# A change to a kernel

A Trainium2 kernel in raw Bass. Each change is traced through the code before it is run; then its result is given, and at the end why.

## The inputs

From the reference program:

~~~python
D_MODEL = 2048
BATCH = 1
SEQ = 256
DEPTH = 2
DEC_BATCH = 1
DEC_SEQ = 64
PAST_LEN = 128
CHUNK = 64
N_META = 16
ROPE_THETA = 10000.0
EPS = 1e-6
Q_BLOCK = 128
N_AB = (DEPTH + 1) // 2
N_CD = DEPTH // 2
A_HEADS = 8
A_KV_HEADS = 2
A_HEAD_DIM = D_MODEL // 2 // A_HEADS
IDX_HEADS = 16
IDX_DIM = 64
TOPK_MAX = 256
B_HEADS = 8
B_Q_RANK = D_MODEL // 4
B_KV_RANK = D_MODEL // 8
B_NOPE = 128
B_ROPE = 64
B_V = D_MODEL // 2 // B_HEADS
C_WIDTH = D_MODEL // 2
C_BLOCKS = 8
C_BLOCK = C_WIDTH // C_BLOCKS
CONV_W = 4
RG_C = 8.0
D_HEADS = 4
D_KDIM = D_MODEL // 2 // D_HEADS
D_VDIM = 256
D_FF = 4 * D_MODEL
AB_SPLITS = [A_HEADS * A_HEAD_DIM, A_KV_HEADS * A_HEAD_DIM, A_KV_HEADS * A_HEAD_DIM,
             IDX_HEADS * IDX_DIM, IDX_DIM, IDX_HEADS, B_Q_RANK, B_KV_RANK, B_ROPE]
AB_IN = sum(AB_SPLITS)
AB_OUT = A_HEADS * A_HEAD_DIM + B_HEADS * B_V
CD_SPLITS = [C_WIDTH, C_WIDTH, D_HEADS * D_KDIM, D_HEADS * D_KDIM, D_HEADS * D_VDIM, D_HEADS * D_VDIM]
~~~

The reference program's inputs, by name, type and shape:

~~~text
x_prompt: float32 [1, 256, 2048]
x_sample: float32 [1, 64, 2048]
cache_a_k: float32 [1, 1, 128, 2, 128]
cache_a_v: float32 [1, 1, 128, 2, 128]
cache_a_kidx: float32 [1, 1, 128, 64]
cache_b_latent: float32 [1, 1, 128, 256]
cache_b_krope: float32 [1, 1, 128, 64]
state_c_conv: float32 [1, 1, 3, 1024]
state_c_h: float32 [1, 1, 1024]
state_d_s: float32 [1, 1, 4, 256, 256]
meta_tokens: float32 [16, 2048]
norm_mix: float32 [2, 2048]
norm_mlp: float32 [2, 2048]
ab_w_in: float32 [1, 2048, 3472]
ab_w_out: float32 [1, 2048, 2048]
a_q_norm: float32 [1, 128]
a_k_norm: float32 [1, 128]
b_q_lat_norm: float32 [1, 512]
b_w_uq: float32 [1, 512, 1536]
b_kv_lat_norm: float32 [1, 256]
b_w_ukv: float32 [1, 256, 2048]
b_qn_norm: float32 [1, 128]
b_qr_norm: float32 [1, 64]
b_kn_norm: float32 [1, 128]
b_kr_norm: float32 [1, 64]
cd_w_in: float32 [1, 2048, 6144]
cd_w_out: float32 [1, 2048, 2048]
c_conv_w: float32 [1, 4, 1024]
c_conv_b: float32 [1, 1024]
c_gate_a_w: float32 [1, 8, 128, 128]
c_gate_a_b: float32 [1, 1024]
c_gate_x_w: float32 [1, 8, 128, 128]
c_gate_x_b: float32 [1, 1024]
c_lambda: float32 [1, 1024]
d_out_norm: float32 [1, 256]
mlp_w_up: float32 [2, 2048, 8192]
mlp_w_down: float32 [2, 8192, 2048]
~~~

## The kernel

This version passes the check below. Parts that the changes do not touch are left out, as marked.

~~~python
from contextlib import ExitStack
import numpy as np
import concourse.bass as bass
from concourse import mybir
F32 = mybir.dt.float32
F32R = mybir.dt.float32r
ACT = mybir.ActivationFunctionType
ALU = mybir.AluOpType
P = 128
D = 2048
KT = D // P
NS_TOK, NMETA, SEQ = 64, 16, 256
TP = NMETA + SEQ
T = NS_TOK + TP
PAST = 128
KEYS = PAST + T
CHUNK = 64
EPS = 1e-6
# ... lines 19 to 22 left out
U_UQ = U_ABIN + CU * N_ABIN
U_KN = U_UQ + 6
# ... lines 25 to 39 left out
KA, KK, WI, QI, CKV, VA, CQ, QA = 0, 2, 3, 4, 12, 14, 16, 20
CX, CG, DK, DQ, DV, DG = 0, 8, 16, 24, 32, 40
# ... lines 42 to 44 left out
SEG = [0, 208, 416, 752]
# ... lines 46 to 48 left out
TOPK_S, TOPK_P = (PAST + NS_TOK) // 4, SEQ // 4
NEG, TAKEN = -1e30, -3e38
GAIN = {}
_n = 0
# ... lines 53 to 59 stand in the diff
GAMMA = [1.0 - 2.0 ** (-5.0 - h) for h in range(4)]
def at(i, per, c):
    if i is None:
        return c
    return i * per + c
class Chain:
    def __init__(self, eng, sem):
        self.eng, self.sem, self.n = eng, sem, 0
    def mark(self, ins):
        ins.then_inc(self.sem, 1)
        self.n += 1
        return self.n
    def need(self, n):
        self.eng.wait_ge(self.sem, n)
    def link(self, ins):
        self.need(self.mark(ins))
def build(nc, x_in, wstream, gains_in, cst_in, tabs_in, adm_in, ret_in, decq_in,
# ... lines 77 to 79 left out
    with ctx:
        def sem(name):
            return ctx.enter_context(nc.semaphore(name))
        base, end = 16512, 229344
        cur = [base]
        def keep(name, shape, dt=F32):
# ... lines 86 to 89 left out
        def place(name, shape, offset, dt=F32):
            size = int(np.prod(shape[1:])) * 4
            assert offset % 32 == 0 and offset + size <= end, (name, offset, size, end)
            return nc.alloc_sbuf_tensor_at(name, shape, dt, offset=offset)
        TB = T * 4
# ... lines 95 to 100 left out
        tab = keep("tab", [P, 4, T])
        rstd = keep("rstd", [P, T])
        gains = keep("gains", [P, NGAIN])
# ... lines 104 to 112 left out
        ident, swap, ones, pairs = (cst[:, i, :] for i in range(4))
        decq = place("decq", [P, 4, NS_TOK], tab_at + 2 * TB)
        A = cur[0]
        xh = place("xh", [P, KT, T], A, F32R)
# ... lines 117 to 126 stand in the diff
        kn = place("kn", [P, 8, KEYS], B + 12 * TB)
        C = B + 28 * TB
        kpad = place("kpad", [P, 4, KEYS], C)
        C2 = C + 4 * KEYS * 4
        adm = place("adm", [P, SEG[3]], C2)
# ... lines 132 to 141 stand in the diff
        rb4 = place("rb4", [P, 4, T], W + 3 * SEG[3] * 4)
        sqm = place("sqm", [P, 4, T], W + 3 * SEG[3] * 4)
        sdr = place("sdr", [P, T], W + 3 * SEG[3] * 4 + 4 * TB)
# ... lines 145 to 147 left out
        V = W + 9 * 1024 + 4096 + 3072
        kA = place("kA", [P, 2, KEYS], V)
        kk = place("kk", [P, KEYS], V + 2 * KEYS * 4)
        vA = place("vA", [P, 4, 256], V + 3 * KEYS * 4)
# ... lines 152 to 157 stand in the diff
        mt2 = place("mt2", [P, 4, T], B + 36 * TB)
        ssq = place("ssq", [P, 4, T], W)
        sst = place("sst", [P, 4, T], W + 4 * TB)
# ... lines 161 to 183 left out
        PS = ctx.enter_context(nc.psum_tensor("PS", [P, 8, 512], F32))
        def gcol(name, i=0, rows=slice(0, P)):
            c = GAIN[name] + i
            return gains[rows, c:c + 1]
        stage_full = [sem(f"stage_full{i}") for i in range(NR)]
        hi_ready = sem("hi_ready")
        lo_ready = sem("lo_ready")
        unit_done = sem("unit_done")
        evac = sem("evac")
        const_in = sem("const_in")
        x_in_s = sem("x_in_s")
        past_in = sem("past_in")
        pad_zero = sem("pad_zero")
        xh_ready, xl_ready = sem("xh_ready"), sem("xl_ready")
# ... lines 198 to 216 stand in the diff
        sc_psum, smax, p_ready, pn_ready = sem("sc_psum"), sem("smax"), sem("p_ready"), sem("pn_ready")
# ... lines 218 to 249 left out
        X_FINAL = [0, G_MLP0, G_CDIN, G_MLP1]
# ... lines 251 to 271 stand in the diff
            for s in range(NR):
                sp.dma_start(stage[:, s, :], wstream[s]).then_inc(stage_full[s], 16)
            with sp.Fori(1, N_UNITS // NR) as i:
                for s in range(NR):
                    sp.wait_ge(lo_ready, i * NR + (s + 1 - NR))
                    sp.dma_start(stage[:, s, :], wstream[i * NR + s]).then_inc(stage_full[s], 16)
            for u in range(N_UNITS // NR * NR, N_UNITS):
                sp.wait_ge(lo_ready, u - NR + 1)
                sp.dma_start(stage[:, u % NR, :], wstream[u]).then_inc(stage_full[u % NR], 16)
        @block.scalar
        def _(act):
            ch = Chain(act, achain)
            def split(u, i=None, per=0):
                s = u % NR
                act.wait_ge(stage_full[s], at(i, 16 * per // NR, 16 * (u // NR + 1)))
                if u >= NR:
                    act.wait_ge(unit_done, at(i, per, u - NR + 1))
                act.activation(w_hi[:, s, :], stage[:, s, :], ACT.Copy).then_inc(hi_ready, 1)
# ... lines 290 to 294 left out
            def norm_prep(n):
                if n == 0:
                    act.wait_ge(x_in_s, 16)
                    act.wait_ge(const_in, 48)
                else:
                    act.wait_ge(evac, X_FINAL[n])
                for t in range(KT):
                    act.activation(xh[:, t, :], x[:, t, :], ACT.Copy,
                                   scale=gcol("norm", 16 * n + t)).then_inc(xh_ready, 1)
            def rms(n):
                def f():
                    act.wait_ge(ssum_done, n + 1)
# ... lines 307 to 329 stand in the diff
                        g = g0 + s
# ... lines 331 to 336 left out
                    if 2 <= s < 10:
# ... lines 338 to 341 left out
                        act.activation(pta[:, g % 2], PS[:, 4, :].rearrange("p (a b) -> p a b", a=4),
                                       ACT.Copy).then_inc(pta_ready, 1)
# ... lines 344 to 380 left out
            act.dma_start(kk[:, 0:PAST], past_kk).then_inc(past_in, 16)
            act.dma_start(vA[:, 0, :], past_v).then_inc(past_in, 16)
            act.dma_start(lat[:, :, 0:PAST], past_lat).then_inc(past_in, 16)
# ... lines 384 to 389 left out
            act.activation(spt[:, 1, :], spt[:, 0, :], ACT.Exp, scale=-1.0).then_inc(sp_exp, 1)
            def ab_piece(g, j):
                if g == 1:
                    if j == 4:
# ... lines 394 to 404 stand in the diff
                    if (g, j) == (gc, k + 4):
                        for h in (2 * n, 2 * n + 1):
# ... lines 407 to 410 left out
                            act.activation(rt[:, h % 2, 0:416], PS[:, b, 0:416], ACT.Relu, scale=1.0 / 32)
                            act.activation(rt[:, h % 2, 416:752], PS[:, b + 1, 0:336], ACT.Relu,
# ... lines 413 to 419 stand in the diff
                    act.activation(sdm[:, 0, :], PS[:, 7, 0:T], ACT.Sqrt, scale=1.0 / 256,
                                   bias=gcol("eps")).then_inc(latsd, 1)
                    act.wait_ge(va_psum, 1)
                    act.activation(vA[:, 2:4, :], PS[:, 5, :].rearrange("p (a b) -> p a b", a=2), ACT.Copy)
                    act.activation(vA[0:80, 1, :], PS[0:80, 6, 0:256], ACT.Copy).then_inc(tok_copied, 1)
                if g == 5 and j == 4:
                    act.wait_ge(evac, 5)
                    act.activation(sqm[:], zt[:, CQ:CQ + 4, :], ACT.Square).then_inc(latsq, 1)
                if g == 5 and j == 6:
                    act.wait_ge(latms, 2)
                    act.activation(sdm[:, 1, :], PS[:, 0, 0:T], ACT.Sqrt, scale=1.0 / 512,
                                   bias=gcol("eps")).then_inc(latsd, 1)
                if (g, j) in ((6, 4), (7, 3)):
                    if g == 6:
# ... lines 434 to 439 stand in the diff
                                   bias=gcol("eps", rows=slice(0, 8))).then_inc(qa_sd, 1)
            for g in range(N_ABIN):
                for j in range(NR, CU + NR):
                    split(U_ABIN + CU * g + j)
                    if g == 0 and j == NR + 5:
# ... lines 445 to 454 stand in the diff
                if k % 2:
                    c = k // 2
# ... lines 457 to 481 stand in the diff
                    step(U_ABOUT + CU * c, i, 2 * CU)
# ... lines 483 to 487 left out
            def gate_piece(c, j):
                g = c - 2
                if 0 <= g < 4:
                    if j == 4:
                        act.wait_ge(evac, G_CDIN + 1 + g // 2)
# ... lines 493 to 584 left out
        def _(dve):
            ch = Chain(dve, dchain)
            def split(u, i=None, per=0):
                s = u % NR
                dve.wait_ge(hi_ready, at(i, per, u + 1))
                dve.tensor_tensor(w_lo[:, s, :], stage[:, s, :], w_hi[:, s, :].bitcast(F32),
                                  ALU.subtract).then_inc(lo_ready, 1)
# ... lines 592 to 594 left out
            def norm_prep(n):
                if n:
                    dve.wait_ge(evac, X_FINAL[n])
                for t in range(KT):
                    dve.wait_ge(xh_ready, 16 * n + t + 1)
                    dve.scalar_tensor_tensor(xl[:, t, :], x[:, t, :], gcol("norm", 16 * n + t),
                                             xh[:, t, :].bitcast(F32), ALU.mult,
                                             ALU.subtract).then_inc(xl_ready, 1)
# ... lines 603 to 609 left out
            def take_scaled(u0, g, dst, i=None, su=0, sg=0):
                dve.wait_ge(unit_done, at(i, su, u0 + CU))
                dve.tensor_tensor(dst, banks(g), rstd4, ALU.mult).then_inc(evac, 1)
            def take_added(u0, g, dst, i=None, su=0, sg=0):
                dve.wait_ge(unit_done, at(i, su, u0 + CU))
# ... lines 615 to 653 stand in the diff
                        g = g0 + s
# ... lines 655 to 657 left out
                        for q in range(3):
                            src = PS[:, 2 * (g % 2) + q // 2, SEG[q] - 416 * (q // 2):SEG[q + 1] - 416 * (q // 2)]
# ... lines 660 to 722 left out
            ch.link(dve.tensor_scalar(z_, lam, -1.0, 0.0, ALU.mult, ALU.max))
            ch.link(dve.scalar_tensor_tensor(u_, u_, 2.0, z_, ALU.mult, ALU.add))
            dve.tensor_scalar(sp8[:, 0, :], u_, 8.0, None, ALU.mult).then_inc(sp_ready, 1)
# ... lines 726 to 731 stand in the diff
                    kA_, kk_ = kA[:, :, PAST:], kk[:, PAST:]
# ... lines 733 to 753 stand in the diff
                        dve.tensor_tensor(kk_, kk_, sdm[:, 0, :], ALU.mult).then_inc(k_turned, 1)
                if g in (2, 3):
# ... lines 756 to 767 stand in the diff
                            dve.wait_ge(tok_copied, 1)
                            dve.wait_ge(past_in, 80)
# ... lines 770 to 794 left out
                if g == 5 and j >= 4:
# ... lines 796 to 798 left out
                    rows = [q for q in range(3) if r < (TOPK_S if q == 0 else TOPK_P) // 8]
# ... lines 800 to 806 left out
                if g == 6 and j == 4:
                    ch.link(dve.tensor_scalar(biasA[:], acc[:], TAKEN / 2, NEG, ALU.is_gt, ALU.mult))
                    dve.tensor_tensor(biasA[:], biasA[:], adm[:], ALU.add).then_inc(bias_ready, 1)
# ... lines 810 to 828 stand in the diff
                    ab_piece(g, j)
# ... lines 830 to 848 stand in the diff
                    step(U_ABOUT + CU * c, i, 2 * CU)
# ... lines 850 to 973 left out
        def _(pe):
            def product(u, j, kt, rh, rl, first, last, bank0, m=4, i=None, su=0, width=T):
                s = u % NR
                for o in range(m):
                    c = 512 * j + P * o
                    wh, wl = w_hi[:, s, c:c + P], w_lo[:, s, c:c + P]
                    out = PS[:, bank0 + o, 0:width]
                    pe.matmul(out, wh, rh, start=first, stop=False)
                    pe.matmul(out, wh, rl, start=False, stop=False)
                    mm = pe.matmul(out, wl, rh, start=False, stop=last)
                return mm
            def chunk(u0, g, xh, xl, i=None, su=0, sg=0, need=None, hook=None):
                if g >= 2 or i is not None:
                    pe.wait_ge(evac, at(i, sg, g - 1))
                for k in range(CU):
# ... lines 989 to 995 left out
                    mm.then_inc(unit_done, 1)
# ... lines 997 to 1000 left out
            def sum_squares(n):
                def f(k=5):
# ... lines 1003 to 1005 left out
                    if n:
                        pe.wait_ge(evac, NORM_G[n])
                    for j in range(4):
# ... lines 1009 to 1032 stand in the diff
                        g = g0 + s
                        if s >= 2:
# ... lines 1035 to 1052 left out
                    if s >= 3:
# ... lines 1054 to 1059 left out
                        for q, (t0, t1_) in enumerate(QN):
                            out = PS[:, 6 + g % 2, t0:t1_]
                            n = t1_ - t0
                            full = {0: [(0, 0)], 1: [(1, 2)], 2: [(2, 2), (3, 3)]}[q]
                            pe.matmul(out, values(h, 1)[0:80], ptb[0:80, g % 2, q, 0:n], start=True,
                                      stop=False)
                            for a, (slot, k) in enumerate(full):
                                mm = pe.matmul(out, values(h, k), pta[:, g % 2, slot, 0:n], start=False,
                                               stop=a == len(full) - 1)
                        mm.then_inc(o_psum, 1)
            pe.wait_ge(const_in, 48)
# ... lines 1071 to 1078 stand in the diff
                    if (g, k) == (1, 1):
# ... lines 1080 to 1104 stand in the diff
                            pe.wait_ge(qi_turned, 2)
                            pe.wait_ge(kpad_ready, 1)
                        if n == 3:
                            pe.wait_ge(evac, 4)
# ... lines 1109 to 1130 left out
                    if (g, k) == (5, 1):
                        pe.wait_ge(evac, 5)
# ... lines 1133 to 1136 left out
                    if (g, k) in ((6, 1), (7, 0)):
                        pe.wait_ge(evac, g)
                        pe.wait_ge(qa_sq, g - 5)
                        for j in range(4):
# ... lines 1141 to 1163 stand in the diff
                    pe.wait_ge(latsd, 1)
# ... lines 1165 to 1172 left out
            pe.wait_ge(latl_ready, 1)
            pe.wait_ge(qa_turned, 1)
            for c in range(3):
                if c:
                    pe.wait_ge(qkv_evac, c)
                for k in range(2):
                    u = U_UQ + 2 * c + k
                    pe.wait_ge(lo_ready, u + 1)
                    for j in range(2):
                        kt = 2 * k + j
                        mm = product(u, j, kt, qlath[:, kt, :], qlatl[:, kt, :], kt == 0, kt == 3, 4)
# ... lines 1184 to 1216 stand in the diff
                                 stop=True)
# ... lines 1218 to 1344 left out
        def _(pool):
# ... lines 1346 to 1362 left out
            def send(dst, src):
                pool.dma_start(dst, src).then_inc(out_s, 16)
# ... lines 1365 to 1370 stand in the diff
            for slot, (src, dst) in enumerate(((0, 0), (0, 32), (32, 0), (32, 32))):
# ... lines 1372 to 1374 left out
            e.then_inc(kpad_ready, 1)
            send(k_out, kA[:, :, PAST:])
            send(kk_out, kk[:, PAST:])
            pool.wait_ge(evac, 4)
            send(v_out, zt[:, VA:VA + 2, :])
            pool.wait_ge(lat_ready, 1)
# ... lines 1381 to 1490 left out
    kdec = np.zeros((P, 4, 3), np.float32)
# ... lines 1492 to 1508 left out
def kernel(**inputs):
    import concourse.bacc as _bacc
    from concourse.bass_utils import run_bass_kernel_spmd as _run
    np_ = np
    a = {k: np_.asarray(v) for k, v in inputs.items()}
    f4 = np_.float32
    tabs, cst, adm, ret, kdec, decq = constants()
# ... lines 1516 to 1564 left out
    mkr = np_.zeros((P, 1), f4)
# ... lines 1566 to 1571 stand in the diff
        + [a["a_q_norm"][0][:, None], a["a_k_norm"][0][:, None], kkg, pair_rows(a["b_qr_norm"][0]),
           a["b_qn_norm"][0][:, None], a["b_kn_norm"][0][:, None], cols(a["b_q_lat_norm"][0]),
# ... lines 1574 to 1580 stand in the diff
    past_v = a["cache_a_v"][0, 0].reshape(PAST, 256)
    past_lat = a["cache_b_latent"][0, 0].T.reshape(2, P, PAST).transpose(1, 0, 2)
# ... lines 1583 to 1595 left out
    for name, shape in outs:
# ... lines 1597 to 1602 left out
    y, k, v, lat = rows(o["y"]), rows(o["k"]), rows(o["v"]), rows(o["lat"])
    kk = o["kk"].T
# ... lines 1605 to 1614 left out
    return tuple(np_.ascontiguousarray(z) for z in res)
~~~

## The check

Each version is built for the chip and then run in the instruction-level simulator with its race detector on. The run must end, and the outputs must be finite and agree with the reference within bounds. A version can fail by a data race, a semaphore race, a deadlock, NaN or inf, wrong values, a read of memory that it has not written, or a refusal by the build. The simulator fills memory that was never written with NaN and refuses most reads of bytes that still belong to an earlier tile.

## Change 1, to the kernel above

~~~diff
--- before.py
+++ after.py
@@ -53,7 +53,7 @@
 for _name, _w in (("norm", 64), ("aq", 1), ("ak", 1), ("kk", 1), ("qr", 1), ("qn", 1), ("kn", 1),
                   ("qlat", 4), ("kvlat", 2), ("conv_w", 32), ("conv_b", 8), ("ga_b", 8), ("gx_b", 8),
                   ("lam", 8), ("dn", 2), ("h0", 8), ("eps", 1), ("mkr", 1), ("mki", 1), ("kdec", 12),
-                  ("sel128", 15), ("sel64", 15)):
+                  ("sel128", 15), ("sel64", 15), ("selpair", 14)):
     GAIN[_name] = _n
     _n += _w
 NGAIN = _n
@@ -117,10 +117,14 @@
         xl = place("xl", [P, KT, T], A + KT * TB, F32R)
         moh = place("moh", [P, KT, T], A, F32R)
         mol = place("mol", [P, KT, T], A + KT * TB, F32R)
-        qlath = place("qlath", [P, 4, T], A + 8 * TB, F32R)
-        lath = place("lath", [P, 2, KEYS], A + 12 * TB, F32R)
-        qlatl = place("qlatl", [P, 4, T], A + 24 * TB, F32R)
-        latl = place("latl", [P, 2, KEYS], A + 28 * TB, F32R)
+        qlath = place("qlath", [P, 4, T], A, F32R)
+        qlatl = place("qlatl", [P, 4, T], A + KT * TB, F32R)
+        lath = place("lath", [P, 2, KEYS], A + 8 * TB, F32R)
+        latl = place("latl", [P, 2, KEYS], A + 8 * TB + 2 * KEYS * 4, F32R)
+        sdq = place("sdq", [P, 2, T], A + 14 * TB)
+        sqq = place("sqq", [P, 12, T], A + 20 * TB)
+        rbq = place("rbq", [P, 4, T], A + 24 * TB)
+        sdk = place("sdk", [P, KEYS], A + 28 * TB)
         B = A + 2 * KT * TB
         zt = place("zt", [P, 28, T], B)
         qb = place("qb", [P, 12, T], B)
@@ -132,10 +136,7 @@
         C3 = C2 + SEG[3] * 4
         lat = place("lat", [P, 2, KEYS], C3)
         W = C3 + 2 * KEYS * 4
-        sqb = place("sqb", [P, 2, KEYS], W)
-        sdb = place("sdb", [P, 2, KEYS], W + 2 * KEYS * 4)
-        ra = place("ra", [P, 2, T], W + 4 * KEYS * 4)
-        rb = place("rb", [P, 2, T], W + 4 * KEYS * 4 + 2 * TB)
+        sqk = place("sqk", [P, 2, 4, KEYS], W)
         acc = place("acc", [P, SEG[3]], W)
         rt = place("rt", [P, 2, SEG[3]], W + SEG[3] * 4)
         sq4 = place("sq4", [P, 4, T], W + SEG[3] * 4)
@@ -152,6 +153,7 @@
         biasA = place("biasA", [P, SEG[3]], V + 3 * KEYS * 4 + 4096)
         sdm = place("sdm", [P, 2, T], V + 3 * KEYS * 4 + 4096 + SEG[3] * 4)
         vB = place("vB", [P, 4, 1024], V)
+        pairrow = place("pairrow", [P, 4, P], V + 16384)
         hh = place("hh", [P, 16, T], B, F32R)
         hl = place("hl", [P, 16, T], B + 16 * TB, F32R)
         mt1 = place("mt1", [P, 4, T], B + 32 * TB)
@@ -198,19 +200,20 @@
         ssq_ready, ssum_done, rms_ready = sem("ssq_ready"), sem("ssum_done"), sem("rms_ready")
         dchain, achain, pchain = sem("dchain"), sem("achain"), sem("pchain")
         hh_ready, hl_ready, hsq_done = sem("hh_ready"), sem("hl_ready"), sem("hsq_done")
-        sq_ready, msq_ready, sd_ready = sem("sq_ready"), sem("msq_ready"), sem("sd_ready")
-        ab_ready, rot_ready, turned = sem("ab_ready"), sem("rot_ready"), sem("turned")
         latsq, latms, latsd, lat_ready, lath_ready, latl_ready = (
             sem("latsq"), sem("latms"), sem("latsd"), sem("lat_ready"), sem("lath_ready"),
             sem("latl_ready"))
         va_psum, tok_copied = sem("va_psum"), sem("tok_copied")
-        k_sq, k_ab, k_psum, k_sd, k_rinv, k_turned = (sem("k_sq"), sem("k_ab"), sem("k_psum"), sem("k_sd"),
+        k_sq, k_ms, k_psum, k_sd, k_rinv, k_turned = (sem("k_sq"), sem("k_ms"), sem("k_psum"), sem("k_sd"),
                                                       sem("k_rinv"), sem("k_turned"))
-        qi_ab, qi_psum, qi_turned = sem("qi_ab"), sem("qi_psum"), sem("qi_turned")
-        qa_sq, qa_ms, qa_sd, qa_rinv, qa_bc, qa_ab, qa_sw, qa_turned = (
-            sem("qa_sq"), sem("qa_ms"), sem("qa_sd"), sem("qa_rinv"), sem("qa_bc"), sem("qa_ab"),
-            sem("qa_sw"), sem("qa_turned"))
-        kpad_ready = sem("kpad_ready")
+        qi_turned = sem("qi_turned")
+        qa_sq, qa_ms, qa_sd, qa_rinv, qa_bc, qa_turned = (
+            sem("qa_sq"), sem("qa_ms"), sem("qa_sd"), sem("qa_rinv"), sem("qa_bc"), sem("qa_turned"))
+        qb_sq, qb_ms, qb_sd, qb_rinv, qb_bc, qb_turned = (
+            sem("qb_sq"), sem("qb_ms"), sem("qb_sd"), sem("qb_rinv"), sem("qb_bc"), sem("qb_turned"))
+        kn_sq, kn_ms, kn_sd, kn_rinv, kn_bc, kn_turned = (
+            sem("kn_sq"), sem("kn_ms"), sem("kn_sd"), sem("kn_rinv"), sem("kn_bc"), sem("kn_turned"))
+        kpad_ready, pair_ready = sem("kpad_ready"), sem("pair_ready")
         idx_psum, relu_ready, idx_added, bias_ready = (sem("idx_psum"), sem("relu_ready"),
                                                        sem("idx_added"), sem("bias_ready"))
         qkv_evac = sem("qkv_evac")
@@ -251,21 +254,6 @@
         NORM_G = [G_ABIN, G_MLP0, G_CDIN, G_MLP1]
         def SB(n):
             return 4 * (1 - NORM_G[n] % 2) + 3
-        def turn_tasks():
-            b = [dict(src=qb[:, c, :], dst=qb[:, c, :], g=gcol("qn"), m=ones, n=128, tab=None)
-                 for c in range(8)]
-            b += [dict(src=qb[:, 8 + c, :], dst=qb[:, 8 + c, :], g=gcol("qr"), m=pairs, n=64, tab=2)
-                  for c in range(4)]
-            b += [dict(src=kn[:, c, :], dst=kn[:, c, :], g=gcol("kn"), m=ones, n=128, tab=None)
-                  for c in range(8)]
-            ni = ri = 0
-            for j, t in enumerate(b):
-                t["j"], t["ni"], t["ri"] = j, ni, ri
-                t["w"] = KEYS if t["dst"].shape[-1] == KEYS else T
-                ni += bool(t["n"])
-                ri += t["tab"] is not None
-            return b
-        TURN_B = turn_tasks()
         IDX_AT = [(3, 4), (3, 5), (3, 6)] + [(4, k) for k in range(5)]
         @block.sync
         def _(sp):
@@ -307,23 +295,6 @@
                     act.activation(rstd[:], PS[:, SB(n), 0:T], ACT.Sqrt, scale=1.0 / D,
                                    bias=gcol("eps")).then_inc(rms_ready, 1)
                 return f
-            def turn(tasks):
-                prev = None
-                for t in tasks + [None]:
-                    if t is not None and t["n"]:
-                        ni, w = t["ni"], t["w"]
-                        if ni >= 2:
-                            act.wait_ge(msq_ready, ni - 1)
-                        act.activation(sqb[:, ni % 2, 0:w], t["src"], ACT.Square).then_inc(sq_ready, 1)
-                    if prev is not None:
-                        p = prev
-                        if p["n"]:
-                            act.wait_ge(msq_ready, p["ni"] + 1)
-                            if p["j"] >= 2:
-                                act.wait_ge(turned, p["j"] - 1)
-                            act.activation(sdb[:, p["ni"] % 2, 0:p["w"]], PS[:, p["ni"] % 2, 0:p["w"]],
-                                           ACT.Sqrt, scale=1.0 / p["n"], bias=gcol("eps")).then_inc(sd_ready, 1)
-                    prev = t
             def attend(g0, h0):
                 for s in range(8 + 3):
                     if s < 8:
@@ -394,11 +365,11 @@
                         act.wait_ge(evac, 1)
                         act.activation(sq4[:, 0:3], zt[:, 0:3, :], ACT.Square).then_inc(k_sq, 1)
                     if j == 6:
-                        act.wait_ge(k_psum, 1)
+                        act.wait_ge(k_ms, 1)
                         act.activation(sdr[0:8], PS[0:8, 0, 0:T], ACT.Sqrt, bias=gcol("eps", rows=slice(0, 8))
                                        ).then_inc(k_sd, 1)
                     if j == 8:
-                        act.wait_ge(k_psum, 2)
+                        act.wait_ge(k_psum, 1)
                         act.activation(wiT[:].rearrange("p a b -> p (a b)"), PS[:, 0, 0:48],
                                        ACT.Copy).then_inc(tok_copied, 1)
                 for n, (gc, k) in enumerate(IDX_AT):
@@ -413,7 +384,7 @@
                                            scale=1.0 / 32).then_inc(relu_ready, 1)
                 if g == 4 and j == 9:
                     act.wait_ge(evac, 4)
-                    act.wait_ge(qi_psum, 2)
+                    act.wait_ge(qi_turned, 2)
                     act.activation(sqm[:, 0:2, :], zt[:, CKV:CKV + 2, :], ACT.Square).then_inc(latsq, 1)
                 if g == 4 and j == 10:
                     act.wait_ge(latms, 1)
@@ -434,6 +405,12 @@
                         act.wait_ge(idx_added, 16)
                     act.wait_ge(evac, g)
                     act.activation(sq4[:], zt4[:, g - 1], ACT.Square).then_inc(qa_sq, 1)
+                if g == 6 and j == 8:
+                    act.wait_ge(lat_ready, 2)
+                    act.wait_ge(past_in, 80)
+                    act.activation(qlath[:], zt[:, CQ:CQ + 4, :], ACT.Copy).then_inc(lath_ready, 1)
+                if g == 6 and j == 11:
+                    act.activation(lath[:], lat[:], ACT.Copy).then_inc(lath_ready, 1)
                 if (g, j) in ((6, 6), (7, 4)):
                     act.wait_ge(qa_ms, g - 5)
                     act.activation(sdr[0:8], PS[0:8, 4 * (1 - g % 2), 0:T], ACT.Sqrt,
@@ -445,10 +422,6 @@
                         rms(0)()
                     ab_piece(g, j)
             ab_piece(7, 3)
-            act.wait_ge(lat_ready, 2)
-            act.wait_ge(past_in, 80)
-            act.activation(qlath[:], zt[:, CQ:CQ + 4, :], ACT.Copy)
-            act.activation(lath[:], lat[:], ACT.Copy).then_inc(lath_ready, 1)
             for k in range(6):
                 split(U_UQ + 4 + k)
                 ab_piece(7, 4 + k)
@@ -457,25 +430,31 @@
                     act.wait_ge(unit_done, U_UQ + 2 * c + 2)
                     if c == 0:
                         act.wait_ge(k_turned, 2)
+                    act.activation(sqq[:, 4 * c:4 * c + 4], PS[:, 4:8, 0:T], ACT.Square).then_inc(qb_sq, 1)
                     act.activation(qb[:, 4 * c:4 * c + 4, :], PS[:, 4:8, 0:T], ACT.Copy).then_inc(qkv_evac, 1)
+            act.wait_ge(qb_ms, 1)
+            act.activation(sdq[0:8], PS[0:8, 0:2, 0:T], ACT.Sqrt, bias=gcol("eps", rows=slice(0, 8))
+                           ).then_inc(qb_sd, 1)
             attend(0, 0)
             for c in range(2):
                 split(U_KN + 4 + c)
                 act.wait_ge(unit_done, U_KN + c + 1)
                 if c == 0:
                     act.wait_ge(out_s, 64)
-                act.activation(kn[:, 4 * c:4 * c + 4, :], PS[:, 4 * c:4 * c + 4, 0:KEYS],
-                               ACT.Copy).then_inc(qkv_evac, 1)
+                act.activation(kn[:, 4 * c:4 * c + 4, :], PS[:, 0:4, 0:KEYS], ACT.Copy)
+                act.activation(sqk[:, c], PS[:, 0:4, 0:KEYS], ACT.Square).then_inc(kn_sq, 1)
             for c in range(2):
                 split(U_V + 4 + c)
                 act.wait_ge(unit_done, U_V + c + 1)
                 dst = vB[:, :, 512 * c:512 * c + 512]
-                act.activation(dst[0:80, 1, :], PS[0:80, 4 * c + 1, :], ACT.Copy)
-                act.activation(dst[:, 0, :], PS[:, 4 * c, :], ACT.Copy)
-                act.activation(dst[:, 2:4, :], PS[:, 4 * c + 2:4 * c + 4, :], ACT.Copy).then_inc(qkv_evac, 1)
-            act.wait_ge(qkv_evac, 7)
-            turn(TURN_B)
-            act.wait_ge(turned, len(TURN_B))
+                act.activation(dst[0:80, 1, :], PS[0:80, 1, :], ACT.Copy)
+                act.activation(dst[:, 0, :], PS[:, 0, :], ACT.Copy)
+                act.activation(dst[:, 2:4, :], PS[:, 2:4, :], ACT.Copy).then_inc(qkv_evac, 1)
+                if c == 0:
+                    act.wait_ge(kn_ms, 1)
+                    act.activation(sdk[0:8], PS[0:8, 4, 0:KEYS], ACT.Sqrt, bias=gcol("eps", rows=slice(0, 8))
+                                   ).then_inc(kn_sd, 1)
+            act.wait_ge(kn_turned, 2)
             attend(8, 8)
             with act.Fori(0, 2) as i:
                 for c in range(2):
@@ -615,39 +594,6 @@
                 dve.tensor_tensor(dst, banks(g), dst, ALU.add).then_inc(evac, 1)
             x4 = x[:].rearrange("p (c m) t -> p c m t", m=4)
             z24 = z2[:].rearrange("p (c m) t -> p c m t", m=4)
-            def turn(tasks):
-                prev = None
-                for t in tasks + [None]:
-                    if t is not None and t["tab"] is not None:
-                        ri, k = t["ri"], t["tab"]
-                        if ri >= 2:
-                            dve.wait_ge(rot_ready, ri - 1)
-                        if t["g"] is None:
-                            dve.tensor_tensor(ra[:, ri % 2, :], t["src"], tab[:, k, :], ALU.mult)
-                            dve.tensor_tensor(rb[:, ri % 2, :], t["src"], tab[:, k + 1, :],
-                                              ALU.mult).then_inc(ab_ready, 1)
-                        else:
-                            dve.scalar_tensor_tensor(ra[:, ri % 2, :], t["src"], t["g"], tab[:, k, :],
-                                                     ALU.mult, ALU.mult)
-                            dve.scalar_tensor_tensor(rb[:, ri % 2, :], t["src"], t["g"], tab[:, k + 1, :],
-                                                     ALU.mult, ALU.mult).then_inc(ab_ready, 1)
-                    if prev is not None:
-                        p = prev
-                        if p["n"]:
-                            sd = sdb[:, p["ni"] % 2, 0:p["w"]]
-                            dve.wait_ge(sd_ready, p["ni"] + 1)
-                            ch.link(dve.reciprocal(sd, sd))
-                            if p["tab"] is None:
-                                dve.scalar_tensor_tensor(p["dst"], p["src"], p["g"], sd, ALU.mult,
-                                                         ALU.mult).then_inc(turned, 1)
-                            else:
-                                dve.wait_ge(rot_ready, p["ri"] + 1)
-                                dve.tensor_tensor(p["dst"], PS[:, 2 + p["ri"] % 2, 0:T], sd,
-                                                  ALU.mult).then_inc(turned, 1)
-                        else:
-                            dve.wait_ge(rot_ready, p["ri"] + 1)
-                            dve.tensor_copy(p["dst"], PS[:, 2 + p["ri"] % 2, 0:T]).then_inc(turned, 1)
-                    prev = t
             def attend(g0, h0, bias, scale):
                 for s in range(8 + 3):
                     if s < 8:
@@ -726,6 +672,13 @@
             dve.tensor_scalar(sp8[:, 1, :], u_, -8.0, None, ALU.mult).then_inc(sp_ready, 1)
             def tabb(k, n):
                 return tab[:, k, :].unsqueeze(1).to_broadcast([P, n, T])
+            def half_sines(out, q, k, side, gain=None):
+                a, b = (slice(0, 64), slice(64, P)) if side == 0 else (slice(64, P), slice(0, 64))
+                n = q.shape[1]
+                tb = tab[a, k + 1, :].unsqueeze(1).to_broadcast([64, n, T])
+                if gain is None:
+                    return dve.tensor_tensor(out[b], q[a], tb, ALU.mult)
+                return dve.scalar_tensor_tensor(out[b], q[a], gcol(gain, rows=a), tb, ALU.mult, ALU.mult)
             def ab_piece(g, j):
                 side = PS[:, 4 * (1 - g % 2):4 * (1 - g % 2) + 4, 0:T]
                 if g == 1:
@@ -733,21 +686,23 @@
                     if j == 4:
                         dve.wait_ge(evac, 1)
                         ka = zt[:, KA:KA + 2, :]
-                        dve.scalar_tensor_tensor(kA_, ka, gcol("ak"), tabb(0, 2), ALU.mult, ALU.mult)
-                        dve.scalar_tensor_tensor(rb4[:, 0:2], ka, gcol("ak"), tabb(1, 2), ALU.mult, ALU.mult)
-                        dve.scalar_tensor_tensor(kk_, zt[:, KK, :], gcol("kk"), tab[:, 2, :], ALU.mult, ALU.mult)
-                        dve.scalar_tensor_tensor(rb4[:, 2], zt[:, KK, :], gcol("kk"), tab[:, 3, :], ALU.mult,
-                                                 ALU.mult).then_inc(k_ab, 1)
+                        half_sines(rb4[:, 0:2], ka, 0, 0, "ak")
+                        half_sines(rb4[:, 0:2], ka, 0, 1, "ak")
+                        ch.mark(dve.scalar_tensor_tensor(kA_, ka, gcol("ak"), tabb(0, 2), ALU.mult, ALU.mult))
+                    if j == 5:
+                        k_ = zt[:, KK:KK + 1, :]
+                        half_sines(rb4[:, 2:3], k_, 2, 0, "kk")
+                        half_sines(rb4[:, 2:3], k_, 2, 1, "kk")
+                        ch.link(dve.scalar_tensor_tensor(kk_, zt[:, KK, :], gcol("kk"), tab[:, 2, :], ALU.mult,
+                                                         ALU.mult))
+                        ch.mark(dve.tensor_tensor(kA_, kA_, rb4[:, 0:2], ALU.add))
+                        ch.mark(dve.tensor_tensor(kk_, kk_, rb4[:, 2], ALU.add))
                     if j == 6:
-                        dve.wait_ge(k_psum, 1)
-                        dve.wait_ge(k_ab, 1)
-                        dve.tensor_tensor(kA_, kA_, PS[:, 1:3, 0:T], ALU.add)
-                        dve.tensor_tensor(kk_, kk_, PS[:, 3, 0:T], ALU.add)
                         dve.wait_ge(k_sd, 1)
                         dve.reciprocal(sdr[0:8], sdr[0:8]).then_inc(k_rinv, 1)
                     if j == 8:
-                        dve.wait_ge(k_psum, 2)
-                        dve.wait_ge(k_rinv, 1)
+                        dve.wait_ge(k_psum, 1)
+                        ch.need(ch.n)
                         dve.tensor_tensor(kA_, kA_, PS[:, 1:3, 0:T], ALU.mult).then_inc(k_turned, 1)
                         ch.link(dve.tensor_scalar(sdm[:, 0, :], PS[:, 3, 0:T], gcol("mkr"), gcol("mki"),
                                                   ALU.mult, ALU.add))
@@ -756,12 +711,14 @@
                     q4 = zt4[:, g - 1]
                     if j == 4:
                         dve.wait_ge(evac, g)
-                        dve.tensor_tensor(rb4[:], q4, tabb(3, 4), ALU.mult)
-                        dve.tensor_tensor(q4, q4, tabb(2, 4), ALU.mult).then_inc(qi_ab, 1)
+                        half_sines(rb4, q4, 2, 0)
+                    if j == 5:
+                        ch.mark(half_sines(rb4, q4, 2, 1))
                     if j == 6:
-                        dve.wait_ge(qi_psum, g - 1)
-                        dve.wait_ge(qi_ab, g - 1)
-                        dve.tensor_tensor(q4, q4, side, ALU.add).then_inc(qi_turned, 1)
+                        ch.mark(dve.tensor_tensor(q4, q4, tabb(2, 4), ALU.mult))
+                    if j == 7:
+                        ch.need(ch.n)
+                        dve.tensor_tensor(q4, q4, rb4[:], ALU.add).then_inc(qi_turned, 1)
                 for n, (gc, k) in enumerate(IDX_AT):
                     if (g, j) == (gc, k + 5):
                         if n == 0:
@@ -810,19 +767,26 @@
                 if g < 6:
                     return
                 q4 = zt4[:, g - 1]
+                if (g, j) in ((6, 4), (7, 3)):
+                    dve.wait_ge(evac, g)
+                    half_sines(rb4, q4, 0, 0, "aq")
+                if (g, j) in ((6, 5), (7, 3)):
+                    ch.mark(half_sines(rb4, q4, 0, 1, "aq"))
                 if (g, j) in ((6, 6), (7, 4)):
                     dve.wait_ge(qa_sd, g - 5)
                     dve.reciprocal(sdr[0:8], sdr[0:8]).then_inc(qa_rinv, 1)
-                if (g, j) in ((6, 8), (7, 6)):
+                    ch.mark(dve.scalar_tensor_tensor(q4, q4, gcol("aq"), tabb(0, 4), ALU.mult, ALU.mult))
+                if (g, j) in ((6, 7), (7, 5)):
+                    ch.need(ch.n)
+                    ch.mark(dve.tensor_tensor(q4, q4, rb4[:], ALU.add))
+                if (g, j) in ((6, 9), (7, 6)):
                     dve.wait_ge(qa_bc, g - 5)
-                    dve.wait_ge(evac, g)
-                    ch.link(dve.scalar_tensor_tensor(q4, q4, gcol("aq"), side, ALU.mult, ALU.mult))
-                    dve.tensor_tensor(rb4[:], q4, tabb(1, 4), ALU.mult)
-                    dve.tensor_tensor(q4, q4, tabb(0, 4), ALU.mult).then_inc(qa_ab, 1)
-                if (g, j) in ((6, 11), (7, 9)):
-                    dve.wait_ge(qa_sw, g - 5)
-                    dve.wait_ge(qa_ab, g - 5)
-                    dve.tensor_tensor(q4, q4, side, ALU.add).then_inc(qa_turned, 1)
+                    ch.need(ch.n)
+                    dve.tensor_tensor(q4, q4, side, ALU.mult).then_inc(qa_turned, 1)
+                if g == 6 and j == 10:
+                    dve.wait_ge(lath_ready, 1)
+                    dve.tensor_tensor(qlatl[:], zt[:, CQ:CQ + 4, :], qlath[:].bitcast(F32),
+                                      ALU.subtract).then_inc(latl_ready, 1)
             for g in range(N_ABIN):
                 for j in range(NR, CU + NR):
                     split(U_ABIN + CU * g + j)
@@ -830,19 +794,40 @@
                 if g == 0:
                     rms(0)
                 take_scaled(U_ABIN + CU * g, g, zt4[:, g])
-            dve.wait_ge(lath_ready, 1)
-            dve.tensor_tensor(qlatl[:], zt[:, CQ:CQ + 4, :], qlath[:].bitcast(F32), ALU.subtract)
-            dve.tensor_tensor(latl[:], lat[:], lath[:].bitcast(F32), ALU.subtract).then_inc(latl_ready, 1)
+            ab_piece(7, 3)
             for k in range(6):
                 split(U_UQ + 4 + k)
                 ab_piece(7, 4 + k)
+                if k == 3:
+                    dve.wait_ge(lath_ready, 2)
+                    dve.tensor_tensor(latl[:], lat[:], lath[:].bitcast(F32), ALU.subtract).then_inc(latl_ready, 1)
+            dve.wait_ge(qb_sd, 1)
+            dve.reciprocal(sdq[0:8], sdq[0:8]).then_inc(qb_rinv, 1)
             dve.wait_ge(bias_ready, 1)
             attend(0, 0, biasA, 128 ** -0.5)
-            for u in range(4):
-                split(U_KN + 4 + u)
-            dve.wait_ge(qkv_evac, 7)
-            turn(TURN_B)
-            dve.wait_ge(turned, len(TURN_B))
+            for c in range(3):
+                if c < 2:
+                    split(U_KN + 4 + c)
+                dve.wait_ge(qb_bc, c + 1)
+                q4 = qb[:, 4 * c:4 * c + 4, :]
+                e = dve.scalar_tensor_tensor(q4, q4, gcol("qn" if c < 2 else "qr"), PS[:, 4:8, 0:T], ALU.mult,
+                                             ALU.mult)
+                e.then_inc(qb_turned, 1)
+            split(U_KN + 6)
+            dve.wait_ge(qb_turned, 3)
+            half_sines(rbq, q4, 2, 0)
+            ch.mark(half_sines(rbq, q4, 2, 1))
+            ch.link(dve.tensor_tensor(q4, q4, tabb(2, 4), ALU.mult))
+            dve.tensor_tensor(q4, q4, rbq[:], ALU.add).then_inc(qb_turned, 1)
+            dve.wait_ge(kn_sd, 1)
+            dve.reciprocal(sdk[0:8], sdk[0:8]).then_inc(kn_rinv, 1)
+            split(U_KN + 7)
+            for c in range(2):
+                dve.wait_ge(kn_bc, c + 1)
+                k4 = kn[:, 4 * c:4 * c + 4, :]
+                dve.scalar_tensor_tensor(k4, k4, gcol("kn"), PS[:, 4 * (1 - c):4 * (1 - c) + 4, 0:KEYS], ALU.mult,
+                                         ALU.mult).then_inc(kn_turned, 1)
+            dve.wait_ge(kn_turned, 2)
             attend(8, 8, adm, 192 ** -0.5)
             with dve.Fori(0, 2) as i:
                 for c in range(2):
@@ -1009,24 +994,6 @@
                         mm = pe.matmul(PS[:, SB(n), 0:T], ones, ssq[:, j, :], start=j == 0, stop=j == 3)
                     mm.then_inc(ssum_done, 1)
                 return f
-            def turn(tasks):
-                for t in tasks:
-                    w = t["w"]
-                    if t["n"]:
-                        ni = t["ni"]
-                        pe.wait_ge(sq_ready, ni + 1)
-                        if ni >= 2:
-                            pe.wait_ge(sd_ready, ni - 1)
-                        pe.matmul(PS[:, ni % 2, 0:w], t["m"], sqb[:, ni % 2, 0:w], start=True,
-                                  stop=True).then_inc(msq_ready, 1)
-                    if t["tab"] is not None:
-                        ri = t["ri"]
-                        pe.wait_ge(ab_ready, ri + 1)
-                        if t["j"] >= 2 and ri >= 2:
-                            pe.wait_ge(turned, t["j"] - 1)
-                        out = PS[:, 2 + ri % 2, 0:T]
-                        pe.matmul(out, ident, ra[:, ri % 2, :], start=True, stop=False)
-                        pe.matmul(out, swap, rb[:, ri % 2, :], start=False, stop=True).then_inc(rot_ready, 1)
             def attend(g0, scores, values):
                 for s in range(8 + 3):
                     if s < 8:
@@ -1071,8 +1038,8 @@
             def sel(kind, j):
                 c = GAIN[kind] + 7 - j
                 return gains[:, c:c + 8]
-            def spread(out, j):
-                return pe.matmul(out, ident[0:8, j:j + 1].to_broadcast([8, P]), sdr[0:8], start=True, stop=True)
+            def spread(out, j, rows):
+                return pe.matmul(out, ident[0:8, j:j + 1].to_broadcast([8, P]), rows, start=True, stop=True)
             def ab_side(g):
                 def hook(k):
                     bank = 4 * (1 - g % 2)
@@ -1080,25 +1047,17 @@
                         pe.wait_ge(evac, 1)
                         pe.wait_ge(k_sq, 1)
                         for j, kind in enumerate(("sel128", "sel128", "sel64")):
-                            pe.matmul(PS[0:8, 0, 0:T], sel(kind, j), sq4[:, j, :], start=j == 0, stop=j == 2)
-                        pe.wait_ge(k_ab, 1)
-                        for j in range(3):
-                            mm = pe.matmul(PS[:, 1 + j, 0:T], swap, rb4[:, j, :], start=True, stop=True)
-                        mm.then_inc(k_psum, 1)
+                            mm = pe.matmul(PS[0:8, 0, 0:T], sel(kind, j), sq4[:, j, :], start=j == 0,
+                                           stop=j == 2)
+                        mm.then_inc(k_ms, 1)
                     if (g, k) == (1, 3):
                         pe.wait_ge(k_rinv, 1)
                         for j in range(3):
-                            spread(PS[:, 1 + j, 0:T], j)
+                            spread(PS[:, 1 + j, 0:T], j, sdr[0:8])
                         for q, (t0, _, _) in enumerate(QT):
                             mm = pe.transpose(PS[:, 0, 16 * q:16 * q + 16], zt[0:16, WI, t0:t0 + P],
                                               ident[0:16, 0:16])
                         mm.then_inc(k_psum, 1)
-                    if g in (2, 3) and k == 1:
-                        pe.wait_ge(evac, g)
-                        pe.wait_ge(qi_ab, g - 1)
-                        for j in range(4):
-                            mm = pe.matmul(PS[:, bank + j, 0:T], swap, rb4[:, j, :], start=True, stop=True)
-                        mm.then_inc(qi_psum, 1)
                     if (g, k) in IDX_AT:
                         n = IDX_AT.index((g, k))
                         if n == 0:
@@ -1141,23 +1100,16 @@
                             mm = pe.matmul(PS[0:8, bank, 0:T], sel("sel128", j), sq4[:, j, :], start=j == 0,
                                            stop=j == 3)
                         mm.then_inc(qa_ms, 1)
-                    if (g, k) in ((6, 3), (7, 1)):
+                    if (g, k) in ((6, 3), (7, 2)):
                         pe.wait_ge(qa_rinv, g - 5)
                         for j in range(4):
-                            mm = spread(PS[:, bank + j, 0:T], j)
+                            mm = spread(PS[:, bank + j, 0:T], j, sdr[0:8])
                         mm.then_inc(qa_bc, 1)
-                    if (g, k) in ((6, 6), (7, 4)):
-                        pe.wait_ge(qa_ab, g - 5)
-                        for j in range(4):
-                            mm = pe.matmul(PS[:, bank + j, 0:T], swap, rb4[:, j, :], start=True, stop=True)
-                        mm.then_inc(qa_sw, 1)
                 return hook
             for g in range(N_ABIN):
                 if g == 2:
                     pe.wait_ge(k_turned, 2)
                     pe.wait_ge(tok_copied, 1)
-                if g == 3:
-                    pe.wait_ge(qi_turned, 1)
                 if g == 4:
                     pe.wait_ge(relu_ready, 6)
                 if g == 5:
@@ -1184,33 +1136,70 @@
                     mm.then_inc(unit_done, 1)
                     ab_side(7)(2 * c + k)
             pe.wait_ge(qa_turned, 2)
+            pe.wait_ge(qb_sq, 3)
+            for j in range(8):
+                pe.matmul(PS[0:8, 0, 0:T], sel("sel128", j), sqq[:, j, :], start=j == 0, stop=j == 7)
+            for j in range(4):
+                c = GAIN["selpair"] + 6 - 2 * j
+                mm = pe.matmul(PS[0:8, 1, 0:T], gains[:, c:c + 8], sqq[:, 8 + j, :], start=j == 0, stop=j == 3)
+            mm.then_inc(qb_ms, 1)
+            pe.wait_ge(qb_sd, 1)
             pe.wait_ge(qkv_evac, 3)
             def scores_a(h, out, t0, k0, k1):
                 return pe.matmul(out, zt[:, QA + h, t0:t0 + P], kA[:, h // 4, k0:k1], start=True, stop=True)
             attend(0, scores_a, lambda h, k: vA[:, k, P * (h // 4):P * (h // 4) + P])
             pe.wait_ge(mol_ready, 8)
-            for c in range(2):
-                u = U_KN + c
-                pe.wait_ge(lo_ready, u + 1)
-                for j in range(2):
-                    mm = product(u, j, j, lath[:, j, :], latl[:, j, :], j == 0, j == 1, 4 * c, width=KEYS)
-                mm.then_inc(unit_done, 1)
-            for c in range(2):
+            def spread_qb(c):
+                if c:
+                    pe.wait_ge(qb_turned, c)
+                for j in range(4):
+                    if c < 2:
+                        mm = spread(PS[:, 4 + j, 0:T], 4 * c + j, sdq[0:8, 0, :])
+                    else:
+                        mm = pe.matmul(PS[:, 4 + j, 0:T], pairrow[0:8, j], sdq[0:8, 1, :], start=True, stop=True)
+                mm.then_inc(qb_bc, 1)
+            def values_b(c):
                 u = U_V + c
                 s = u % NR
                 pe.wait_ge(lo_ready, u + 1)
-                pe.wait_ge(qkv_evac, 4 + c)
                 for k, (a, b) in enumerate(KTILE):
-                    out = PS[0:b - a, 4 * c + k, :]
+                    out = PS[0:b - a, k, :]
                     for j in range(2):
                         wh, wl = w_hi[:, s, 512 * j:512 * j + 512], w_lo[:, s, 512 * j:512 * j + 512]
                         pe.matmul(out, lath[:, j, a:b], wh, start=j == 0, stop=False)
                         pe.matmul(out, latl[:, j, a:b], wh, start=False, stop=False)
                         mm = pe.matmul(out, lath[:, j, a:b], wl, start=False, stop=j == 1)
                 mm.then_inc(unit_done, 1)
-            pe.wait_ge(qkv_evac, 7)
-            turn(TURN_B)
-            pe.wait_ge(turned, len(TURN_B))
+            pe.wait_ge(qb_rinv, 1)
+            pe.wait_ge(pair_ready, 1)
+            pe.wait_ge(latl_ready, 2)
+            for c in range(2):
+                spread_qb(c)
+                u = U_KN + c
+                pe.wait_ge(lo_ready, u + 1)
+                if c:
+                    pe.wait_ge(kn_sq, c)
+                for j in range(2):
+                    mm = product(u, j, j, lath[:, j, :], latl[:, j, :], j == 0, j == 1, 0, width=KEYS)
+                mm.then_inc(unit_done, 1)
+            spread_qb(2)
+            pe.wait_ge(kn_sq, 2)
+            values_b(0)
+            pe.wait_ge(qb_turned, 3)
+            for j in range(8):
+                mm = pe.matmul(PS[0:8, 4, 0:KEYS], sel("sel128", j), sqk[:, j // 4, j % 4, :], start=j == 0,
+                               stop=j == 7)
+            mm.then_inc(kn_ms, 1)
+            pe.wait_ge(qkv_evac, 4)
+            values_b(1)
+            pe.wait_ge(kn_rinv, 1)
+            for c in range(2):
+                if c:
+                    pe.wait_ge(qkv_evac, 5)
+                for j in range(4):
+                    mm = spread(PS[:, 4 * (1 - c) + j, 0:KEYS], 4 * c + j, sdk[0:8])
+                mm.then_inc(kn_bc, 1)
+            pe.wait_ge(kn_turned, 2)
             def scores_b(h, out, t0, k0, k1):
                 pe.matmul(out, qb[:, h, t0:t0 + P], kn[:, h, k0:k1], start=True, stop=False)
                 return pe.matmul(out, qb[:, 8 + h // 2, t0:t0 + P], kpad[:, 2 + h % 2, k0:k1], start=False,
@@ -1365,6 +1354,11 @@
                 outs[0] += 16
             pool.memset(kpad[:], 0.0).then_inc(pad_zero, 1)
             sum_squares(0)
+            pool.wait_ge(const_in, 48)
+            for j in range(4):
+                e = pool.tensor_copy(pairrow[0:8, j].rearrange("p (r e f) -> p r e f", r=2, e=2),
+                                     ident[0:8, 2 * j:2 * j + 2].unsqueeze(1).unsqueeze(3).to_broadcast([8, 2, 2, 32]))
+            e.then_inc(pair_ready, 1)
             pool.wait_ge(k_turned, 2)
             pool.wait_ge(pad_zero, 1)
             pool.wait_ge(past_in, 80)
@@ -1566,6 +1560,8 @@
     mkr[32:64] = mkr[96:128] = 1
     sel = np_.zeros((P, 2, 15), f4)
     sel[:, 0, 7] = 1 / 128
+    selp = np_.zeros((P, 14), f4)
+    selp[:, 6], selp[:, 7] = (1 - mkr[:, 0]) / 64, mkr[:, 0] / 64
     sel[:, 1, 7] = mkr[:, 0] / 64
     gains = np_.concatenate(
         [cols(n) for n in norms]
@@ -1574,7 +1570,7 @@
            cols(a["b_kv_lat_norm"][0])]
         + [cols(a["c_conv_w"][0][j]) for j in range(4)]
         + [cols(a[n][0]) for n in ("c_conv_b", "c_gate_a_b", "c_gate_x_b", "c_lambda", "d_out_norm", "state_c_h")]
-        + [np_.full((P, 1), EPS, f4), mkr, np_.where(mkr > 0, 0, 1).astype(f4), kdec, sel.reshape(P, 30)], 1)
+        + [np_.full((P, 1), EPS, f4), mkr, np_.where(mkr > 0, 0, 1).astype(f4), kdec, sel.reshape(P, 30), selp], 1)
     past_k = a["cache_a_k"][0, 0].transpose(2, 1, 0)
     idx, rope = a["cache_a_kidx"][0, 0].T, a["cache_b_krope"][0, 0].T
     past_kk = np_.concatenate([idx[:32], rope[:32], idx[32:], rope[32:]], 0)
~~~

### Trace

1. Hunks in order.
- The gain table gains `selpair` (14 columns).
- `qlath`, `qlatl`, `lath`, `latl` move inside A; `sdq`, `sqq`, `rbq`, `sdk` are new there.
- `sqk` replaces `sqb/sdb/ra/rb` at W; `pairrow` is new at V+16384.
- Semaphores: `k_ms`, the `qb_*` and `kn_*` families and `pair_ready` come in; the `turn` set, `k_ab`, `qi_ab`, `qi_psum`, `qa_ab`, `qa_sw` go.
- `turn` goes on all engines; Scalar squares and roots for qb and kn.
- Vector: `half_sines` into `rb4`/`rbq` replaces the swap matmuls.
- TensorE: `spread_qb`, `values_b`; KN and V both use banks 0-3.
- Pool builds `pairrow`; the host builds `selp`.

2. Sizes. TB=1344, KEYS=464, so `lath` and `latl` take 3712 bytes each. From A: `qlath` 0-4TB, `lath` and `latl` from 8TB=10752 to 18176, `sdq` from 18816 (14TB) to 16TB, `qlatl` 16-20TB, `sqq` 20-32TB, `rbq` 24-28TB, `sdk` from 28TB. Only `rbq` and `sdk` overlap `sqq`. `pairrow` ends at V+18432. The base of A depends on left-out lines, so the space total cannot be formed; `place` asserts it.

3. Does the early `qlath` write hit `xh` while chunk 6 runs? The packing gives 28 tiles in 7 chunks; the `j` literals and `kt = 2 * k + j` fit CU=8, NR=4, two k-tiles a unit. At (6,8) Scalar has passed `split` with unit_done >= 48+8-4+1 = 53, so units 0-4 of chunk 6 are done, k-tiles 0-9. `qlath` covers k-tiles 0-3. At (6,11) the count is 56, the whole chunk, and only then is `lath` written. `qlatl` follows `lath_ready` 1, over `xl` tiles 0-3. `latl` follows `lath_ready` 2. The unit order itself is in left-out lines, but nothing printed suggests another.

4. Can Scalar stall at (6,8) on `lat_ready` 2? Its root for the second latent is at (5,6); the Vector increment is in left-out lines. The old code needed it by the end of the loop. No printed line puts it after (6,8).

5. `half_sines` at g=1. For side 0 both inputs and the gain start at partition 0 and the output at 64; side 1 is the reverse. Both SBUF inputs of each instruction share a quadrant, so the hang rule that the Trainium skill gives for inputs starting in different quadrants is not met. Value: `out[b] = q[a]*tab[a]`, the old swap of `rb`. The two writes to `rb4`, then `kA_`; at (1,5) `ch.link` waits for a later Vector instruction, and that queue is strict FIFO, before the adds read. At (1,8) `ch.need(ch.n)` covers both adds.

6. PSUM at g=1. Hook (1,1) writes bank 0 and raises `k_ms`; Scalar roots it at (1,6), Vector inverts, hook (1,3) waits `k_rinv` before writing banks 0-3. `k_psum` now reaches only 1, and both waits ask for 1. Scalar then reads bank 0, Vector banks 1-3: no shared bank.

7. g=2,3. `rb4` is read by the add at j=7. Scalar's `sqm`, at the same address, is written at (4,9) after `qi_turned` 2. Hook (3,4) needs `qi_turned` 2, raised at Vector (3,7); that split needs unit_done 28, units k=0..3 of chunk 3, all before the hook. No cycle. The removed wait at g==3 guarded a side-bank read that no longer exists.

8. g=6,7. `q4` is overwritten at (6,6) after `qa_sd`, which follows Scalar's square of it. The add at (6,7) waits for `rb4` and `q4`; the product at (6,9) waits `qa_bc`, raised at hook (6,3). Does `rb4` at (6,4) overwrite `sqm` under TensorE? The read ends at `latms` 2, ahead of `latsd` 2; Vector's wait for it is in left-out lines.
For g=7, hook (7,0) waits `qa_sq` 2 from Scalar `ab_piece(7, 3)`; Vector (7,4) gives `qa_rinv` 2 after UQ unit 0; hook (7,2) comes after unit 2. Vector (7,6) needs unit_done UQ+3. It runs through.

9. UQ. `sqq` is squared from banks 4-7, then copied, and the bank reuse waits `qkv_evac`, raised after both. The ms matmuls use banks 0 and 1 after `qa_turned` 2, when Vector has read them. Selector columns: c=6-2j, so rows 2j and 2j+1 receive `(1-mkr)/64` and `mkr/64`; indices run 0..13 of 14. Concatenation puts `selp` last, as the name table does.

10. `pairrow`: view [8,2,2,32]; element m holds `ident[k, 2j+e]`, e=(m//32)%2, which matches `mkr` rows 32-63 and 96-127. Pool waits `const_in` 48 first, and TensorE waits `pair_ready`. Only rows 0-7 are read, and those are written.

11. After attention A, by hand. TensorE waits `mol_ready` 8, so banks 4-7 are free; moh/mol tiles 0-7 lie in 0-8TB and 16-24TB, clear of `lath`, `latl`, `sdq`; the `sqq` part under mol was read before attention. `spread_qb(0)` -> `qb_bc` 1; KN unit 0 in banks 0-3. Vector's split KN+4 needs unit_done KN+1, already given. `qb_turned` 1 frees banks 4-7; `kn_sq` 1 frees 0-3, its square following the copy on Scalar. Then `spread_qb(2)` after `qb_turned` 2, `values_b(0)` after `kn_sq` 2, and bank 4 for the kn sums after `qb_turned` 3.

12. Does that close in a circle? Vector raises `qb_turned` 3 before `split(U_KN + 6)`, whose Scalar half needs unit_done of `values_b(0)`. Scalar raises `qkv_evac` 4 before waiting `kn_ms`; TensorE raises `kn_ms` before waiting `qkv_evac` 4. `kn_sd` then gives `kn_rinv`; `split(U_KN + 7)` needs only `values_b(1)`. The last spreads use 4-7, then 0-3 after `qkv_evac` 5. All advance.

13. Late aliases. `rbq` and `sdk` overlie `sqq`, read before `qb_ms`. `sqk` (14848 bytes from W) is written after unit_done KN+1, hence after TensorE's attention. `vB` ends exactly at `pairrow`. mol tiles 8-15 overlie `rbq` and `sdk`, and moh the latents; `kn_turned` 2 precedes those writes on every engine. qb tiles 8-11 need the final rotary add: it precedes the kn products on Vector, so `kn_turned` 2 covers it.

14. Weighing. No printed line fails. The riskiest new access is the `qlath` write over `xh` during chunk 6; unit_done >= 53 in `split` closes it. The doubt left is in unseen lines: the base of A, the place of `lat_ready` 2, other users of V+16384. The forecast is a pass.

Verdict before the run: it passes the check (chance of passing: 81 in 100).

### Result

The version failed with a data race.

~~~text
RaceCondition: Single-core race (core 0)
WRITE(zt_79) without proper synchronization with prior op READ(zt_79) which is DVE instruction #77, but this WRITE is only synchronized with DVE instructions through #75.
Prior Instruction I-3002 : DVE TensorTensor wait:S[evac]>=2 out=[dt.float32@rb4_89_set+86016:[[1344, 64], [1, 1344]]] in=[dt.float32@zt_79_set+1344:[[9408, 64], [1, 1344]], dt.float32@tab_54_set+1008:[[1344, 64], [0, 4], [1, 336]]] op=AluOpType.mult 
Current Instruction I-3008 : DVE TensorTensor out=[dt.float32@zt_79_set+1344:[[9408, 128], [1, 1344]]] in=[dt.float32@zt_79_set+1344:[[9408, 128], [1, 1344]], dt.float32@tab_54_set+672:[[1344, 128], [0, 4], [1, 336]]] op=AluOpType.mult  update:S[dchain]++1
~~~

## Trying a fix

The message names a write-after-read inside Vector's stream. I-3002, instruction #77, is `half_sines(rb4, q4, 2, 0)` at (2, 4), reading 64 partitions of `zt`; I-3008 is the in-place `q4` product by `tabb(2, 4)` at (2, 6). `ch.mark` at (2, 5) increments `dchain` but nothing waits for it before (2, 7), so the product is ordered only after #75, likely the evacuation that `evac` 2 counts. The change set this off by computing sines from `q4` and then overwriting it. A repair must wait for the marked second half first; it also covers the first. The slip recurs at (6, 6) and (7, 4), where `qa_sd` counts Scalar's square, not Vector's sine reads, and for `rbq`, whose `q4` is overwritten immediately afterwards.

~~~diff
--- before.py
+++ after.py
@@ -716,4 +716,5 @@
                         ch.mark(half_sines(rb4, q4, 2, 1))
                     if j == 6:
+                        ch.need(ch.n)
                         ch.mark(dve.tensor_tensor(q4, q4, tabb(2, 4), ALU.mult))
                     if j == 7:
@@ -776,4 +777,5 @@
                     dve.wait_ge(qa_sd, g - 5)
                     dve.reciprocal(sdr[0:8], sdr[0:8]).then_inc(qa_rinv, 1)
+                    ch.need(ch.n)
                     ch.mark(dve.scalar_tensor_tensor(q4, q4, gcol("aq"), tabb(0, 4), ALU.mult, ALU.mult))
                 if (g, j) in ((6, 7), (7, 5)):
@@ -817,5 +819,5 @@
             dve.wait_ge(qb_turned, 3)
             half_sines(rbq, q4, 2, 0)
-            ch.mark(half_sines(rbq, q4, 2, 1))
+            ch.link(half_sines(rbq, q4, 2, 1))
             ch.link(dve.tensor_tensor(q4, q4, tabb(2, 4), ALU.mult))
             dve.tensor_tensor(q4, q4, rbq[:], ALU.add).then_inc(qb_turned, 1)
~~~

Each in-place product of `q4` now waits for the second `half_sines` call, and Vector's order brings the first with it. Turning one `mark` into `link` leaves every `dchain` count unchanged. The waits name increments already issued on the same engine, so they close no circle, and no storage moves. The remaining risk is a later fault that this race hid, in the aliases within A, at `pairrow`, or in left-out lines. A pass is likely. Chance of passing: 76 in 100.

The patched version passed the check.

The run confirms that a wait before the in-place product at (2, 6) clears the reported race; the other two edits were not tested alone, and the patched version was not run on a chip. It cures the fault and keeps the half-partition sines. The cause says `qa_sd` counts Scalar's square: `ACT.Square).then_inc(qa_sq, 1)` counts that, and `qa_sd` counts the root. It also blames computing sines from `q4` and then overwriting it; the kernel before did that too, and what is new is the half-partition reads ahead of the overwrite.

## Why change 1 failed

The rule, shown by the message and the pass: to this checker, Vector's queue order alone does not order this overwrite after an earlier half read. Before, `rb4` and `q4` were adjacent products over the same 128 partitions, a pair that passed the check with no wait between; the rotary tiles of `qb` (8 to 11) were rewritten from PSUM after `rot_ready`.

Likely only the checker objects. By the Trainium skill's model of held Vector instructions, the `split` at j = 6 waits until all earlier ones finish (not run). On that model the patch's waits only show the checker an order that a chip keeps anyway.

The trace in hindsight. Step 7 went wrong. It says "`rb4` is read by the add at j=7" and then turns to `sqm` and the removed wait at g==3. It never asks who still reads `q4` when j = 6 overwrites it in place; the first `ch.need` stands at j = 7.

Step 8 repeats the gap. "`q4` is overwritten at (6,6) after `qa_sd`, which follows Scalar's square of it" clears Scalar's read only; no printed wait there covers the two Vector half reads. Step 13 checks aliases of `rbq` but not the in-place product on `qb`. Step 14's "No printed line fails" is therefore false, and its remaining doubt about unseen lines was misplaced: the fault is in printed ones.

Step 5's closing holds: there `ch.link` waits on an instruction after the half writes. Its strict-FIFO remark could not have served for j = 6, where no wait covers the half reads. In the patched version, `ch.need(ch.n)` supplies that wait.

To carry over. When a full-width operation is split into half-partition reads followed by an in-place overwrite, check that a semaphore wait covering every half read, or an explicit drain, stands before the overwrite, even on the same Vector queue, because this checker did not accept queue order here.
